# A change to a kernel

A Trainium2 kernel in raw Bass. Each change is traced through the code before it is run; then its result is given, and at the end why.

## The inputs

From the reference program:

~~~python
D_MODEL = 1024
BATCH = 1
SEQ = 256
DEPTH = 1
MEM_LEN = 256
HEAD_DIM = 64
N_HEADS = D_MODEL // HEAD_DIM
N_KV_GROUPS = 4
HEADS_PER_GROUP = N_HEADS // N_KV_GROUPS
CMP_BLOCK = 32
CMP_STRIDE = 16
SEL_BLOCK = 64
SEL_TOP_N = 16
WINDOW = 512
Q_BLOCK = 128
SEL_Q_CHUNK = 16
CONV_CH = D_MODEL
CONV_WIDTH = 31
X_HEADS = 4
X_HEAD_DIM = D_MODEL // X_HEADS
D_FF = int(math.ceil(8 * D_MODEL / 3 / 256)) * 256
REL_BUCKETS = 32
REL_MAX_DIST = 128
EPS = 1e-6
SPLIT_SIZES = (
    2 * CONV_CH,
    N_HEADS * HEAD_DIM,
    N_KV_GROUPS * HEAD_DIM,
    N_KV_GROUPS * HEAD_DIM,
    N_KV_GROUPS * HEAD_DIM,
    N_KV_GROUPS * HEAD_DIM,
    N_KV_GROUPS * HEAD_DIM,
    N_KV_GROUPS * HEAD_DIM,
    3 * N_HEADS,
    D_MODEL,
    D_MODEL,
)
N_IN = sum(SPLIT_SIZES)
SPLIT_POINTS = tuple(int(v) for v in np.cumsum(SPLIT_SIZES)[:-1])
D_MIX = D_MODEL
D_A = D_MIX // 2
D_B = D_MIX - D_A
A_GROUPS = 8
A_GROUP_DIM = D_A // A_GROUPS
CHUNK = 128
B_HEADS = 8
N_KEYS = 128
def setup_inputs(seed=0):
    out = dict(first_inputs(seed))
    for name, value in second_inputs(seed + 1).items():
        if name != "x":
            out[name + "_2"] = value
    return out
def setup_inputs(seed=0):
    import zlib
    import numpy as np
    out = dict(_drawn_inputs(seed))
    spreads = {}
    factors = {'norm_mix_g': 3.104,
     'conv_ln_g': 2.726,
     'norm_x_g': 6.649,
     'ln_v_g_2': 10.55,
     'ln_v_b_2': 9.861,
     'b_spatial_2': 10.412,
     'out_norm_a_g_2': 10.774,
     'out_norm_b_g_2': 10.305,
     'norm2_g_2': 9.936,
     'final_norm_g_2': 8.178,
     'conv_dw_b': 3.234,
     'conv_ln_b': 4.726,
     'norm_ffn_g': 4.305}
    for name, (base, spread) in spreads.items():
        noise = np.random.default_rng([zlib.crc32(name.encode()), seed]).standard_normal(out[name].shape)
        drawn = base * np.exp(spread * noise) if base else spread * noise
        out[name] = __import__('jax').numpy.asarray(drawn.astype(out[name].dtype))
    for name, factor in factors.items():
        out[name] = (out[name] * factor).astype(out[name].dtype)
    return out
~~~

## The kernel

This version passes the check below. Parts that the changes do not touch are left out, as marked.

~~~python
from contextlib import ExitStack
import math
import numpy as np
import concourse.bass as bass
from concourse import mybir
F32 = mybir.dt.float32
F32R = mybir.dt.float32r
U32 = mybir.dt.uint32
ALU = mybir.AluOpType
ACT = mybir.ActivationFunctionType
AX = mybir.AxisListType.X
# ... lines 12 to 17 stand in the diff
EPS = 1e-6
NEG = -1e30
MAX_FLOOR = -1e29
G, R, HD = 4, 4, 64
NH = G * R
CONV_W = 31
CMP_BLOCK, CMP_STRIDE = 32, 16
NCMP = (S - CMP_BLOCK) // CMP_STRIDE + 1
XH, XHD = 4, 256
FC = 22
H2, HD2 = 8, 64
PH, TOPK, NK = 8, 16, 128
NEXP = 128
# ... lines 31 to 38 stand in the diff
for _name, _n in STAGES:
    FIRST[_name] = UNITS
    UNITS += _n
(G_MIX, G_X, G_FFN, G_FINAL, G_NORM1, G_NORM2, CONV_B, CONV_LNG, CONV_LNB, G_OUT2, G_BOTH) = range(11)
def build(nc, stream, xT_d, memT_d, cols_d, dw_d, onehot_d, relb_d, pos_d, w1_d, w2_d, ident_d, iota_d,
          lnv_d, rope_d, wsT_d, bs_d, lc_d, skT_d, fg_d, out_d):
    ctx = ExitStack()
    with ctx:
        def sb(name, shape, dt=F32):
            return ctx.enter_context(nc.sbuf_tensor(name, shape, dt))
        def sem(name):
            return ctx.enter_context(nc.semaphore(name))
        raw = sb("ring_raw", [P, RING, D])
        w_hi = sb("ring_hi", [P, RING, D], F32R)
        w_lo = sb("ring_lo", [P, RING, D], F32R)
        a_hi = sb("operand_hi", [P, KC, S], F32R)
        a_lo = sb("operand_lo", [P, KC, S], F32R)
        h_hi = sb("hidden_hi", [P, 2, S], F32R)
        h_lo = sb("hidden_lo", [P, 2, S], F32R)
        arena = sb("arena", [P, P * S])
        ident = sb("ident", [P, P])
        ones = sb("ones_mean", [P, P])
        cols = sb("gain_columns", [P, 11, KC])
# ... lines 62 to 69 left out
        def at(offset, *dims):
            n = int(np.prod(dims))
            v = arena[:, offset:offset + n]
            if len(dims) == 2:
                v = v.rearrange("p (a b) -> p a b", a=dims[0])
            elif len(dims) == 3:
                v = v.rearrange("p (a b c) -> p a b c", a=dims[0], b=dims[1])
            elif len(dims) == 4:
                v = v.rearrange("p (a b c d) -> p a b c d", a=dims[0], b=dims[1], c=dims[2])
            return v
        xT = at(0, KC, S)
        hf = at(2048, KC, S)
        sq = at(4096, KC, S)
        cacc = at(6144, KC, S)
        qT = at(8192, KC, S)
        kcT, vcT, ksT, kwT = (at(10240 + 512 * n, 2, S) for n in range(4))
        vrows = at(12288, TT, 512)
# ... lines 87 to 102 stand in the diff
        mean2 = at(32546, KC, 2)
        gate = at(6144, 2, S)
        onehot = at(6144, 512)
        relb = at(6656, NH)
        brow = at(6688, 512)
        pT = at(4096, 2, 2, 384)
        pcT = at(5632, 2, S)
        xprob = at(29936, 2, 512)
        xpT = at(4096, 2, 512)
        ua, va = at(6144, TT, 512), at(7168, TT, 512)
# ... lines 113 to 143 left out
        wall = at(0, P, S)
        tile_hot = act2[:].rearrange("p q (t i) -> p q t i", t=TB)
        fin = at(0, TT, D)
# ... lines 147 to 153 stand in the diff
        unit_done = sem("unit_done")
        bank_free = [sem(f"bank_free{b}") for b in range(8)]
        act_seq, dve_seq, pool_seq = sem("act_seq"), sem("dve_seq"), sem("pool_seq")
        consts_in, const2_in, lnv_in = sem("consts_in"), sem("const2_in"), sem("lnv_in")
        x_in, mem_in = sem("x_in"), sem("mem_in")
        onehot_in = sem("onehot_in")
        w1_in = sem("w1_in")
        init = sem("init")
        norm_sq = sem("norm_sq")
# ... lines 163 to 168 left out
        opnd_hi = sem("opnd_hi")
        opnd_ready = sem("opnd_ready")
        brow_done = sem("brow_done")
# ... lines 172 to 178 stand in the diff
        scores = sem("scores")
        biased = sem("biased")
        exped = sem("exped")
        scale_ready = sem("scale_ready")
        scaled = sem("scaled")
        probsT = sem("probsT")
        attended = sem("attended")
# ... lines 186 to 190 left out
        y_ready = sem("y_ready")
# ... lines 192 to 221 left out
        ehid_ready = sem("ehid_ready")
        fin_copy = sem("fin_copy")
        fin_out = sem("fin_out")
# ... lines 225 to 232 stand in the diff
        SQUARED = [1 + KC * (k - 1) for k in range(6)]
        uses, filled, base = [0] * 8, {}, {}
        def emptied(eng, name):
            b, n = filled[name]
            eng.wait_ge(bank_free[b], n)
        block = ctx.enter_context(nc.Block())
        @block.sync
        def _(sp):
            def load(u, slot, guarded):
                if guarded:
                    sp.wait_ge(lo_ready, u - RING + 1)
                src = stream[u] if isinstance(u, int) else stream[bass.ds(u, 1)].rearrange("a p n -> p (a n)")
                sp.dma_start(raw[:, slot, :], src).then_inc(landed[slot], 16)
# ... lines 246 to 258 left out
        def _(pe):
            def take(b, name=None):
                if uses[b]:
                    pe.wait_ge(bank_free[b], uses[b])
                uses[b] += 1
                if name is not None:
                    filled[name] = (b, uses[b])
            def drained(*banks):
                for b in banks:
                    pe.wait_ge(bank_free[b], uses[b])
            def unit(u):
                pe.wait_ge(lo_ready, u + 1)
# ... lines 271 to 276 left out
            def project_cols(u, b, name=None, first=None):
                s = u % RING
                unit(u)
                take(b, name)
                for c in range(KC):
                    c0 = slice(c * P, (c + 1) * P)
                    if first is not None:
                        chunk_ready(first, c)
                    m = three(bank[b][:, 0:S], w_hi[:, s, c0], w_lo[:, s, c0], a_hi[:, c, :], a_lo[:, c, :],
                              c == 0, c == KC - 1)
                m.then_inc(unit_done, 1)
            def project_rows(u0, b, name, first=None):
                for t in range(TT):
                    take(b + t, (name, t))
                for j in range(4):
                    s = (u0 + j) % RING
                    unit(u0 + j)
                    for k in range(2):
                        c = 2 * j + k
                        if first is not None:
                            chunk_ready(first, c)
                        n0 = slice(k * 512, (k + 1) * 512)
                        for t in range(TT):
                            t0 = slice(t * P, (t + 1) * P)
                            o = bank[b + t][:, :]
                            pe.matmul(o, a_hi[:, c, t0], w_hi[:, s, n0], start=c == 0, stop=False)
                            pe.matmul(o, a_hi[:, c, t0], w_lo[:, s, n0], start=False, stop=False)
                            m = pe.matmul(o, a_lo[:, c, t0], w_hi[:, s, n0], start=False, stop=c == KC - 1)
                    m.then_inc(unit_done, 1)
            def operand(k):
                if k in FROM_PSUM:
                    drained(4, 5, 6, 7)
                else:
                    pe.wait_ge(opnd_ready, READY[k])
            def norm(k, b=3):
                take(b, ("norm", k))
                for c in range(KC):
                    pe.wait_ge(norm_sq, SQUARED[k] + c + 1 if k else 1)
                    m = pe.matmul(bank[b][:, 0:S], ones[:], sq[:, c, :], start=c == 0, stop=c == KC - 1)
                m.then_inc(norm_sum, 1)
            def norm_cols(k, b):
                take(b, ("cols", k))
                for c in range(KC):
                    pe.wait_ge(norm_sq, SQUARED[k] + c + 1)
                    for t in range(TT):
# ... lines 322 to 378 stand in the diff
                return c, slice(s * HD, (s + 1) * HD), 2 * (c // 4) + s, c // 4
            def nsa_scores(hh):
                c, r, g, gp = head(hh)
                for b, kT in enumerate((ksT, kwT)):
# ... lines 383 to 391 left out
            def nsa_transposes(hh):
# ... lines 393 to 398 left out
                for t in range(TT):
                    m = pe.transpose(bank[6 + s][0:NCMP, t * P:(t + 1) * P], prob[:, s, 768 + t * NCMP:768 + (t + 1) * NCMP], ident[:])
                m.then_inc(probsT, 1)
            def nsa_values(hh):
# ... lines 403 to 410 stand in the diff
                    v0 = slice(b * 256 + g * HD, b * 256 + (g + 1) * HD)
                    pe.matmul(o[r, 0:S], vrows[:, 0, v0], pT[:, s, b, 0:S], start=b == 0, stop=False, skip_group_check=True)
                    pe.matmul(o[r, P:S], vrows[:, 1, v0], pT[:, s, b, S:S + P], start=False, stop=False, skip_group_check=True)
# ... lines 414 to 427 stand in the diff
                m = pe.matmul(bank[0][:, 0:S], ones[:], cacc[:, c, :], start=c == 0, stop=c == KC - 1)
            m.then_inc(conv_sum, 1)
            pe.wait_ge(conv_cent, 1)
            take(1, "cvar")
# ... lines 432 to 450 left out
            drained(4, 5, 6, 7)
# ... lines 452 to 650 left out
            def expert_down(u, slot, n, par, last=False):
                pe.wait_ge(lo_ready, u + 1)
                pe.wait_ge(ehid_ready, n + 1)
                for t in range(TT):
                    t0 = slice(t * P, (t + 1) * P)
                    for half in range(2):
                        n0 = slice(half * 512, (half + 1) * 512)
# ... lines 658 to 661 left out
                m.then_inc(unit_done, 1)
# ... lines 663 to 672 left out
                    expert_down(i * RING + (u0 + k), (u0 + k) % RING, i * RING + k, k % 2)
            for n in range(NEXP - RING, NEXP):
# ... lines 675 to 707 stand in the diff
                pool.wait_ge(exped, hh + 1)
                for b in range(3):
                    for t in range(TT):
                        n0, n1 = [(0, P), (P, 384)][t] if b < 2 else (t * NCMP, (t + 1) * NCMP)
                        v = prob[:, s, 384 * b + n0:384 * b + n1]
                        ins = pool.tensor_scalar(v, v, rinv[:, s, 2 * b + t:2 * b + t + 1], 1.0, ALU.mult, ALU.mult)
                ins.then_inc(scaled, 1)
            for h in range(XH):
                pool.wait_ge(xs_rinv, h + 1)
                emptied(pool, ("xs", h))
                for t in range(TT):
                    v = xprob[:, h % 2, t * S:(t + 1) * S]
                    ins = pool.tensor_scalar(v, v, rinv[:, h % 2, t:t + 1], 1.0, ALU.mult, ALU.mult)
                ins.then_inc(xs_scaled, 1)
            pool.wait_ge(norm_sum, 3)
            for dst, src in ((wsT, wsT_d), (rope, rope_d), (bs, bs_d), (lc, lc_d), (skT, skT_d), (iota, iota_d)):
                pool.dma_start(dst, src).then_inc(const2_in, 16)
            for n in range(2):
                pool.dma_start(lnv[:, n, :], lnv_d[n:n + 1, :].to_broadcast([P, 512])).then_inc(lnv_in, 16)
# ... lines 727 to 738 left out
            pool.dma_start(fg, fg_d.to_broadcast([P, D])).then_inc(fg_in, 16)
        @block.scalar
        def _(act):
# ... lines 742 to 747 left out
            def hi_to(n):
                for u in range(rounded[0], min(n, UNITS)):
                    hi(u, u % RING)
                rounded[0] = max(rounded[0], n)
            def after(ins):
                ins.then_inc(act_seq, 1)
                seq[0] += 1
                act.wait_ge(act_seq, seq[0])
            def from_unit(u):
                hi_to(u + RING)
                act.wait_ge(unit_done, u + 1)
            def copy_cols(name, n, dst, scale=1.0, func=ACT.Copy):
                from_unit(U[name] + n)
                b, _ = filled[(name, n)]
                act.activation(dst, bank[b][:, 0:S], func, scale=scale).then_inc(bank_free[b], 1)
            def copy_rows(name, first, dst, scale=1.0, func=ACT.Copy):
                from_unit(first + 3)
                for t in range(TT):
                    b, _ = filled[(name, t)]
                    act.activation(dst[t], bank[b][:, :], func, scale=scale).then_inc(bank_free[b], 1)
            def norm(k, b=3):
                act.wait_ge(norm_sum, k + 1)
                act.activation(std[:], bank[b][:, 0:S], ACT.Sqrt, bias=eps[:, 0:1]).then_inc(bank_free[b], 1)
            def squares(c):
                act.activation(sq[:, c, :], xT[:, c, :], ACT.Square).then_inc(norm_sq, 1)
# ... lines 773 to 779 left out
            def operand(k, source, ready, first=0, scale=None):
                hi_to(FIRST_USE[k] + RING - 1)
                act.wait_ge(unit_done, FIRST_USE[k]) if FIRST_USE[k] else None
                for c in range(KC):
                    ready(c)
                    act.activation(a_hi[:, c, :], source(c), ACT.Copy, scale=1.0 if scale is None else scale(c))\
                       .then_inc(opnd_hi, 1)
            def normed_operand(k, n):
                operand(k, lambda c: hf[:, c, :], lambda c: act.wait_ge(norm_out, KC * n + c + 1))
# ... lines 789 to 801 stand in the diff
                    emptied(act, ("uconv", 2 * (j - 2)))
                b, _ = filled[("uconv", 2 * j + 1)]
# ... lines 804 to 834 stand in the diff
                for b in range(3):
                    for t in range(TT):
                        n0, n1 = [(0, P), (P, 384)][t] if b < 2 else (t * NCMP, (t + 1) * NCMP)
                        v = prob[:, s, 384 * b + n0:384 * b + n1]
# ... lines 839 to 853 stand in the diff
                act.wait_ge(conv_ln, c + 1)
                act.activation(sq[:, c, :], hf[:, c, :], ACT.Silu, bias=cols[:, CONV_LNB, c:c + 1]).then_inc(conv_act, 1)
            operand(O_CONV, lambda c: sq[:, c, :], lambda c: act.wait_ge(conv_act, c + 1))
            hi_to(U["wout"] + RING - 1)
            operand(O_Y, lambda c: hf[:, c, :], lambda c: act.wait_ge(y_ready, c + 1))
# ... lines 859 to 861 left out
            def x_exp(h):
# ... lines 863 to 866 left out
                for t in range(TT):
                    ins = act.activation(xprob[:, s, t * S:(t + 1) * S], bank[s][:, t * S:(t + 1) * S], ACT.Exp,
                                         bias=mx[:, s, t:t + 1], accum_out=sums[:, s, t:t + 1])
                ins.then_inc(bank_free[s], 1)
            hi_to(U["xo"] + RING - 1)
            x_exp(0)
            for h in range(XH):
# ... lines 874 to 879 left out
                act.activation(xpT[:, s, :], bank[2 + s][:, :], ACT.Copy).then_inc(bank_free[2 + s], 1)
                for k in range(2):
# ... lines 882 to 884 left out
                    act.activation(a_hi[:, c, :], bank[b][:, 0:S], ACT.Copy).then_inc(opnd_hi, 1)
# ... lines 886 to 1047 left out
        def _(dve):
# ... lines 1049 to 1053 left out
            def lo_to(n):
                for u in range(split_done[0], min(n, UNITS)):
                    lo(u, u % RING)
                split_done[0] = max(split_done[0], n)
            def after(ins):
                ins.then_inc(dve_seq, 1)
                seq[0] += 1
                dve.wait_ge(dve_seq, seq[0])
            def from_unit(u):
                lo_to(u + RING)
                dve.wait_ge(unit_done, u + 1)
# ... lines 1065 to 1067 left out
            def normed(n, gain, dst):
                rstd(("norm", n))
                for c in range(KC):
                    dve.scalar_tensor_tensor(dst[:, c, :], xT[:, c, :], cols[:, gain, c:c + 1], std[:], ALU.mult, ALU.mult)\
                       .then_inc(norm_out, 1)
            def scaled_rest(k, gain):
                lo_to(FIRST_USE[k] + RING - 1)
                for c in range(KC):
                    dve.wait_ge(opnd_hi, KC * k + c + 1)
                    dve.scalar_tensor_tensor(a_lo[:, c, :], xT[:, c, :], cols[:, gain, c:c + 1], a_hi[:, c, :].bitcast(F32),
                                             ALU.mult, ALU.subtract).then_inc(opnd_ready, 1)
            def operand_rest(k, source):
                lo_to(FIRST_USE[k] + RING - 1)
                h0 = KC * k
                for c in range(KC):
                    dve.wait_ge(opnd_hi, h0 + c + 1)
                    dve.tensor_tensor(a_lo[:, c, :], source(c), a_hi[:, c, :].bitcast(F32), ALU.subtract)\
                       .then_inc(opnd_ready, 1)
            def residual(name):
                for j in range(KC):
                    from_unit(U[name] + j)
                    b, _ = filled[(name, j)]
# ... lines 1090 to 1145 stand in the diff
                if hh >= 2:
                    dve.wait_ge(probsT, hh - 1)
                for b in range(2):
                    for t in range(TT):
                        n0, n1 = ((0, P), (P, 384))[t]
                        ins = dve.tensor_tensor_reduce(prob[:, s, 384 * b + n0:384 * b + n1], bank[b][:, n0:n1],
                                                       bias[:, hh, P:S] if t == 0 else bias[:, hh, 0:S], 1.0, MAX_FLOOR,
                                                       ALU.add, ALU.max, mx[:, s, 2 * b + t:2 * b + t + 1])
                    ins.then_inc(bank_free[b], 1)
                for t in range(TT):
                    j0 = CMP_BLOCK - 1 + P * (1 - t)
                    ins = dve.tensor_tensor_reduce(prob[:, s, 768 + t * NCMP:768 + (t + 1) * NCMP],
# ... lines 1158 to 1163 left out
                dve.tensor_scalar(mx[:, s, :], mx[:, s, :], -1.0, None, ALU.mult).then_inc(biased, 1)
            def nsa_scale(hh):
                s = hh % 2
                dve.wait_ge(exped, hh + 1)
                after(dve.tensor_scalar(rinv[:, s, :], sums[:, s, :], 1e-30, None, ALU.max))
# ... lines 1169 to 1195 stand in the diff
               .then_inc(bank_free[0], 1)
            emptied(dve, "cmean")
            dve.tensor_tensor(hf, cacc, cacc, ALU.mult).then_inc(conv_cent, 1)
            dve.wait_ge(conv_var, 1)
            rstd("cvar")
# ... lines 1201 to 1206 stand in the diff
                b, _ = filled[("pw", j)]
                dve.tensor_tensor(cacc[:, j, :], bank[b][:, 0:S], gcon[:, j, :], ALU.mult).then_inc(bank_free[b], 1)
# ... lines 1209 to 1217 stand in the diff
            rstd(("norm", N_X))
            for j in range(8):
                from_unit(U["xq"] + j)
                b, _ = filled[("xq", j)]
                dve.scalar_tensor_tensor(qT[:, j, :], bank[b][:, 0:S], XHD ** -0.5, std[:], ALU.mult, ALU.mult)\
                   .then_inc(bank_free[b], 1)
            def x_max(h):
# ... lines 1225 to 1227 left out
                dve.tensor_scalar(mx[:, s, 0:TT], mx[:, s, 0:TT], -1.0, None, ALU.mult).then_inc(xs_max, 1)
            lo_to(U["xo"] + RING - 1)
            x_max(0)
            for h in range(XH):
# ... lines 1232 to 1238 left out
                for k in range(2):
                    c = 2 * h + k
                    dve.wait_ge(opnd_hi, KC * O_XO + c + 1)
# ... lines 1242 to 1248 left out
            def ffn_pre(u, par):
                dve.wait_ge(unit_done, u + 1)
# ... lines 1251 to 1531 left out
            for t in range(TT):
                dve.scalar_tensor_tensor(fin[:, t, :], fin[:, t, :], sums[:, 0, t:t + 1], fg, ALU.mult, ALU.mult).then_inc(fin_out, 1)
def c_units(w):
    k, n = w.shape
    return w.reshape(KC, P, n // P, P).transpose(2, 1, 0, 3).reshape(n // P, P, D)
def r_units(w):
    return w.reshape(4, 2, P, 512).transpose(0, 2, 1, 3).reshape(4, P, D)
# ... lines 1539 to 1545 left out
def kernel(**inputs):
# ... lines 1547 to 1550 left out
    feats = np.concatenate([np.arange(h * HD, (h + 1) * HD) for h in heads])
    w = a["w_in"][0]
    cut = np.cumsum([2 * D, NH * HD] + [G * HD] * 6 + [3 * NH, D, D])
    wu, wq, wkc, wvc, wks, wvs, wkw, wvw, wg, wgc, wga = np.split(w, cut[:-1], axis=1)
    glu = np.stack([wu[:, :D].reshape(D, KC, P), wu[:, D:].reshape(D, KC, P)], axis=2).reshape(D, 2 * D)
    wg = wg.reshape(D, 3, NH)[:, [1, 2, 0]][:, :, heads].reshape(D, 3 * NH)
    gates = np.concatenate([wg, np.zeros((D, P - 3 * NH), np.float32)], axis=1)
    xkv, fin, fout = a["xkv_w"][0], a["ffn_in_w"][0], a["ffn_out_w"][0]
    F = FC * P
    fa, fb, fd = c_units(fin[:, :F]), c_units(fin[:, F:]), fout.reshape(FC, P, D)
    ffn = [fa[0], fb[0]]
    for f in range(1, FC):
        ffn += [fa[f], fb[f], fd[f - 1]]
    ffn.append(fd[FC - 1])
    w2i = a["w_in_2"][0]
# ... lines 1566 to 1574 stand in the diff
    cols = np.stack([chunks(v)[:, :, 0] for v in (
        a["norm_mix_g"][0], a["norm_x_g"][0], a["norm_ffn_g"][0], a["final_norm_g"], a["norm1_g_2"][0], a["norm2_g_2"][0],
        a["conv_dw_b"][0], a["conv_ln_g"][0], a["conv_ln_b"][0],
        np.concatenate([a["out_norm_a_g_2"][0], a["out_norm_b_g_2"][0]]))], axis=1)
# ... lines 1579 to 1583 left out
    lc = np.where(seen > 0, np.log(np.maximum(seen, 1)), NEG).astype(np.float32).reshape(TT, P, S).transpose(1, 0, 2)
    inv = (1.0 / (np.float32(10000.0) ** (np.arange(0, HD2, 2, dtype=np.float32) / np.float32(HD2)))).astype(np.float32)
    ang = np.arange(S, dtype=np.float32)[:, None] * inv[None, :]
    rope = np.stack([np.cos(ang), np.sin(ang)], axis=1).astype(np.float32).reshape(TT, P, 2, 32).transpose(1, 0, 2, 3)
# ... lines 1588 to 1594 stand in the diff
        "skT": a["sub_keys_2"][0].transpose(2, 0, 1), "fg": a["final_norm_g_2"][None, :],
    }
# ... lines 1597 to 1605 left out
~~~

## The check

Each version is built for the chip and then run in the instruction-level simulator with its race detector on. The run must end, and the outputs must be finite and agree with the reference within bounds. A version can fail by a data race, a semaphore race, a deadlock, NaN or inf, wrong values, a read of memory that it has not written, or a refusal by the build. The simulator fills memory that was never written with NaN and refuses most reads of bytes that still belong to an earlier tile.

## Change 1, to the kernel above

~~~diff
--- before.py
+++ after.py
@@ -12,6 +12,7 @@
 P = 128
 S = 256
 TT = S // P
+SHIFTS = 16
 D = 1024
 KC = D // P
 RING = 4
@@ -31,8 +32,8 @@
 EARLY = NEXP // 2
 TB = 4
 BLOCKS = S // TB
-STAGES = [("uconv", 16), ("q", 8), ("kc", 2), ("vc", 2), ("ks", 2), ("kw", 2), ("v", 4), ("gates", 1),
-          ("gconv", 8), ("gattn", 8), ("xk", 8), ("xv", 8), ("pw", 8), ("wout", 8), ("xq", 8), ("xo", 8),
+STAGES = [("xk", 8), ("xv", 8), ("kc", 2), ("vc", 2), ("uconv", 16), ("q", 8), ("ks", 2), ("kw", 2), ("gates", 1), ("v", 4),
+          ("gattn", 8), ("gconv", 8), ("pw", 8), ("wout", 8), ("xq", 8), ("xo", 8),
           ("ffn", 3 * FC), ("ua", 4), ("va", 4), ("q2", 4), ("k2", 4), ("v2", 4), ("wout2", 8),
           ("wq2", 2 * PH), ("expert_u", NEXP), ("expert_v", NEXP)]
 FIRST, UNITS = {}, 0
@@ -87,16 +88,16 @@
         gcon = at(13312, KC, S)
         gatt = at(15360, KC, S)
         bias = at(17408, NH, 384)
-        w1 = [at(17408, CMP_BLOCK, P), at(23552, CMP_BLOCK, P)]
-        z = [at(21504, CMP_BLOCK, 2, NCMP), at(22464, CMP_BLOCK, 2, NCMP)]
+        w1 = at(13312, 2, CMP_BLOCK // 2, HD)
+        z = [at(15360, G + 1, S), at(29936, G + 1, S)]
         kx = at(23552, KC, S)
         vx = at(25600, TT, D)
         vconv = at(27648, KC, CONV_W - 1 + S)
         prob = at(29936, 2, 800)
         dw = at(31536, KC, CONV_W)
         w2 = at(31784, 2, P)
-        pos = at(32040, 2, CMP_BLOCK)
-        cmid = at(32104, 2, 2 * NCMP)
+        cmid = at(32040, 2, G * NCMP)
+        posterm = at(32160, 2)
         kcmp = at(32164, 2 * NCMP)
         gates = at(32194, 3, NH, TT)
         vcmp = at(32290, 2, P)
@@ -147,7 +148,7 @@
         fsq = at(2048, TT, D)
         fg = at(4096, D)
         bank = [ctx.enter_context(nc.psum_tensor(f"bank{b}", [P, 512], F32)) for b in range(8)]
-        bias_d = nc.dram_tensor("bias_rows", [NH, P, 512], F32, kind="Internal")
+        bias_d = nc.dram_tensor("bias_rows", [NH, SHIFTS, 512], F32, kind="Internal")
         landed = [sem(f"unit_landed{s}") for s in range(RING)]
         hi_ready = sem("hi_ready")
         lo_ready = sem("lo_ready")
@@ -172,7 +173,8 @@
         brow_sb = sem("brow_sb")
         brow_out = sem("brow_out")
         bias_in = sem("bias_in")
-        z_ready = sem("z_ready")
+        z_in = sem("z_in")
+        gate_sig = sem("gate_sig")
         cmp_h = sem("cmp_h")
         cmp_o = sem("cmp_o")
         taps = sem("taps")
@@ -225,8 +227,8 @@
         fg_in = sem("fg_in")
         stored = sem("stored")
         U = FIRST
-        (O_MIX, O_MEM, O_CONV, O_Y, O_X, O_XO, O_FFN, O_2, O_MIX2, O_PEER, O_EXP) = range(11)
-        FIRST_USE = [U[n] for n in ("uconv", "xk", "pw", "wout", "xq", "xo", "ffn", "ua", "wout2", "wq2", "expert_u")]
+        (O_MEM, O_MIX, O_CONV, O_Y, O_X, O_XO, O_FFN, O_2, O_MIX2, O_PEER, O_EXP) = range(11)
+        FIRST_USE = [U[n] for n in ("xk", "kc", "pw", "wout", "xq", "xo", "ffn", "ua", "wout2", "wq2", "expert_u")]
         FROM_PSUM = (O_XO, O_MIX2)
         READY = [KC * (k + 1 - sum(f < k for f in FROM_PSUM)) for k in range(11)]
         (N_MIX, N_X, N_FFN, N_2, N_PEER) = range(5)
@@ -322,57 +324,39 @@
                         m = pe.matmul(bank[b][:, 2 * t:2 * t + 2], sq[:, c, t * P:(t + 1) * P], mean2[:, c, :],
                                       start=c == 0 and t == 0, stop=c == KC - 1, skip_group_check=True)
                 m.then_inc(col_sum, 1)
+            cj = 0
+            for n in range(8):
+                project_cols(U["xk"] + n, 4 + cj % 4, ("xk", n), O_MEM if n == 0 else None)
+                cj += 1
             pe.wait_ge(onehot_in, 32)
             take(2, "brow")
             pe.matmul(bank[2][0:NH, :], relb[0:32], onehot[0:32], start=True, stop=True).then_inc(brow_done, 1)
             pe.wait_ge(init, 2)
             norm(N_MIX)
-            operand(O_MIX)
-            cj = 0
-            for name in ("uconv", "q", "kc", "vc", "ks", "kw"):
+            project_rows(U["xv"], 0, "xv0")
+            project_rows(U["xv"] + 4, 2, "xv1")
+            for name in ("kc", "vc", "uconv", "q", "ks", "kw"):
                 for n in range(dict(STAGES)[name]):
-                    project_cols(U[name] + n, 4 + cj % 4, (name, n))
+                    project_cols(U[name] + n, 4 + cj % 4, (name, n), O_MIX if (name, n) == ("kc", 0) else None)
                     cj += 1
-            project_rows(U["v"], 0, "v")
-            u = U["gates"]
-            unit(u)
-            for t in range(TT):
-                t0 = slice(t * P, (t + 1) * P)
-                take(2 + t, ("gates", t))
-                for c in range(KC):
-                    n0 = slice(c * P, c * P + 3 * NH)
-                    o, s = bank[2 + t][:, 0:3 * NH], u % RING
-                    pe.matmul(o, a_hi[:, c, t0], w_hi[:, s, n0], start=c == 0, stop=False)
-                    pe.matmul(o, a_hi[:, c, t0], w_lo[:, s, n0], start=False, stop=False)
-                    m = pe.matmul(o, a_lo[:, c, t0], w_hi[:, s, n0], start=False, stop=c == KC - 1)
-            m.then_inc(unit_done, 1)
-            for name in ("gconv", "gattn"):
-                for n in range(8):
-                    project_cols(U[name] + n, 4 + cj % 4, (name, n))
-                    cj += 1
-            pe.wait_ge(w1_in, 16 * 12)
+            pe.wait_ge(w1_in, 16 * 9)
             for kv in range(2):
-                pe.wait_ge(z_ready, kv + 1)
+                pe.wait_ge(z_in, 64 * (kv + 1))
                 take(kv)
-                for l in range(CMP_BLOCK):
-                    m = pe.matmul(bank[kv][:, 0:2 * NCMP], w1[kv][:, l, :], z[kv][:, l, :, :].rearrange("p a b -> p (a b)"),
-                                  start=l == 0, stop=l == CMP_BLOCK - 1)
+                for l in range(CMP_BLOCK // 2):
+                    m = pe.matmul(bank[kv][0:HD, 0:(G + 1) * NCMP], w1[:, kv, l, :],
+                                  z[kv][:, :, 2 * l:2 * l + CMP_STRIDE * (NCMP - 1) + 1:CMP_STRIDE],
+                                  start=l == 0, stop=l == CMP_BLOCK // 2 - 1)
                 m.then_inc(cmp_h, 1)
             drained(0)
             take(2, "kcmp")
-            pe.matmul(bank[2][:, 0:2 * NCMP], w2[:, 0, :], cmid[:, 0, :], start=True, stop=True).then_inc(cmp_o, 1)
+            pe.matmul(bank[2][:, 0:G * NCMP], w2[0:HD, 0, :], cmid[0:HD, 0, :], start=True, stop=True).then_inc(cmp_o, 1)
             drained(1)
             take(3, "vcmp")
-            for g2 in range(2):
-                m = pe.matmul(bank[3][0:NCMP, g2 * P:(g2 + 1) * P], cmid[:, 1, g2 * NCMP:(g2 + 1) * NCMP], w2[:, 1, :],
+            for g in range(G):
+                m = pe.matmul(bank[3][0:NCMP, g * HD:(g + 1) * HD], cmid[0:HD, 1, g * NCMP:(g + 1) * NCMP], w2[0:HD, 1, 0:HD],
                               start=True, stop=True)
             m.then_inc(cmp_o, 1)
-            operand(O_MEM)
-            for n in range(8):
-                project_cols(U["xk"] + n, 4 + cj % 4, ("xk", n))
-                cj += 1
-            project_rows(U["xv"], 0, "xv0")
-            project_rows(U["xv"] + 4, 2, "xv1")
             drained(*range(8))
             def head(hh):
                 c, s = hh // 2, hh % 2
@@ -403,8 +387,8 @@
                 c, r, g, gp = head(hh)
                 s = hh % 2
                 if s == 0:
-                    take(4 + c % 2, ("o", c))
-                o = bank[4 + c % 2]
+                    take(4, ("o", c))
+                o = bank[4]
                 for name in (("pT", 0, hh), ("pT", 1, hh), ("sc", hh)):
                     emptied(pe, name)
                 for b in range(2):
@@ -414,14 +398,29 @@
                 pe.matmul(o[r, 0:S], vcmp[0:NCMP, gp, r], pcT[0:NCMP, s, :], start=False, stop=True,
                           skip_group_check=True).then_inc(attended, 1)
             nsa_scores(0)
+            u = U["gates"]
+            unit(u)
+            for t in range(TT):
+                t0 = slice(t * P, (t + 1) * P)
+                take(4 + t, ("gates", t))
+                for c in range(KC):
+                    n0 = slice(c * P, c * P + 3 * NH)
+                    o, s = bank[4 + t][:, 0:3 * NH], u % RING
+                    pe.matmul(o, a_hi[:, c, t0], w_hi[:, s, n0], start=c == 0, stop=False)
+                    pe.matmul(o, a_hi[:, c, t0], w_lo[:, s, n0], start=False, stop=False)
+                    m = pe.matmul(o, a_lo[:, c, t0], w_hi[:, s, n0], start=False, stop=c == KC - 1)
+            m.then_inc(unit_done, 1)
             nsa_scores(1)
+            project_rows(U["v"], 2, "v")
             nsa_transposes(0)
+            drained(4, 5)
             for hh in range(NH):
                 if hh + 2 < NH:
                     nsa_scores(hh + 2)
                 if hh + 1 < NH:
                     nsa_transposes(hh + 1)
                 nsa_values(hh)
+                project_cols(U["gattn"] + hh, 5, ("gate", hh))
             pe.wait_ge(taps, KC * CONV_W)
             take(0, "cmean")
             for c in range(KC):
@@ -675,33 +674,40 @@
                 expert_down(u0 + n, (u0 + n) % RING, n, n % 2, last=n == NEXP - 1)
         @block.gpsimd
         def _(pool):
+            pool.dma_start(hf, memT_d).then_inc(mem_in, 16)
             pool.dma_start(xT, xT_d).then_inc(x_in, 16)
-            pool.dma_start(ident[:], ident_d).then_inc(consts_in, 16)
-            pool.dma_start(cols[:, 0:10, :], cols_d).then_inc(consts_in, 16)
             pool.dma_start(onehot[0:32], onehot_d).then_inc(onehot_in, 16)
             pool.dma_start(relb[0:32], relb_d).then_inc(onehot_in, 16)
+            pool.dma_start(cols[:, 0:10, :], cols_d).then_inc(consts_in, 16)
+            pool.dma_start(ident[:], ident_d).then_inc(consts_in, 16)
             pool.dma_start(dw, dw_d).then_inc(consts_in, 16)
             pool.memset(ones[:], 1.0 / D).then_inc(init, 1)
             pool.memset(eps[:], EPS).then_inc(init, 1)
             pool.memset(vconv[:, :, 0:CONV_W - 1], 0.0).then_inc(init, 1)
-            for w in (w1[0], w1[1], w2):
-                pool.memset(w, 0.0).then_inc(pool_seq, 1)
-            pool.wait_ge(pool_seq, 3)
             for kv in range(2):
-                for half in range(2):
-                    r = slice(half * HD, (half + 1) * HD)
-                    pool.dma_start(w1[kv][r, :, r], w1_d[kv]).then_inc(w1_in, 16)
-                    pool.dma_start(w2[r, kv, r], w2_d[kv]).then_inc(w1_in, 16)
-                    pool.dma_start(pos[r, kv, :], pos_d[kv]).then_inc(w1_in, 16)
+                pool.memset(z[kv][:, G, :], 0.0).then_inc(pool_seq, 1)
             emptied(pool, "brow")
             pool.wait_ge(brow_sb, 1)
-            pool.dma_start(bias_d.ap(), brow[0:NH].unsqueeze(1).to_broadcast([NH, P, 512])).then_inc(brow_out, 16)
+            pool.dma_start(bias_d.ap(), brow[0:NH].unsqueeze(1).to_broadcast([NH, SHIFTS, 512])).then_inc(brow_out, 16)
+            pool.wait_ge(pool_seq, 2)
+            pool.dma_start(w2[0:HD, 0, 0:HD], w2_d[0]).then_inc(w1_in, 16)
+            pool.dma_start(w2[0:HD, 0, HD:P], w2_d[0]).then_inc(w1_in, 16)
+            pool.dma_start(w2[0:HD, 1, 0:HD], w2_d[1]).then_inc(w1_in, 16)
+            for kv in range(2):
+                pool.dma_start(z[kv][0:HD, G, 0:CMP_BLOCK], pos_d[kv]).then_inc(w1_in, 16)
+                pool.dma_start(z[kv][HD:P, G, 0:CMP_BLOCK - 1], pos_d[kv][:, 1:CMP_BLOCK]).then_inc(w1_in, 16)
+                pool.dma_start(w1[:, kv, :, :].rearrange("p a b -> p (a b)"), w1_d[kv]).then_inc(w1_in, 16)
+            for kv, (name, src) in enumerate((("kc", kcT), ("vc", vcT))):
+                for j in range(2):
+                    emptied(pool, (name, j))
+                for odd in range(2):
+                    r = slice(odd * HD, (odd + 1) * HD)
+                    pool.dma_start(z[kv][0:HD, odd:G:2, :], src[r, :, :]).then_inc(z_in, 16)
+                    pool.dma_start(z[kv][HD:P, odd:G:2, 0:S - 1], src[r, :, 1:S]).then_inc(z_in, 16)
             pool.wait_ge(brow_out, 16)
-            pool.wait_ge(opnd_ready, READY[O_MIX])
-            pool.dma_start(hf, memT_d).then_inc(mem_in, 16)
-            pool.wait_ge(cmp_o, 2)
-            for h in range(NH):
-                pool.dma_start(bias[:, h, :], bass.AP(bias_d, h * P * 512 + P - 1, [[511, P], [1, 384]])).then_inc(bias_in, 16)
+            for p0 in range(0, P, SHIFTS):
+                rows = bass.AP(bias_d, P - 1 - p0, [[511, SHIFTS], [SHIFTS * 512, NH], [1, 384]])
+                pool.dma_start(bias[p0:p0 + SHIFTS, :, :], rows).then_inc(bias_in, 16)
             for hh in range(NH):
                 s = hh % 2
                 pool.wait_ge(scale_ready, hh + 1)
@@ -789,13 +795,22 @@
             def row_std(v, n):
                 act.wait_ge(stat_ready, n)
                 act.activation(v, v, ACT.Sqrt, bias=eps[:, 0:1]).then_inc(stat_std, 1)
-            hi_to(RING)
+            operand(O_MEM, lambda c: hf[:, c, :], lambda c: act.wait_ge(mem_in, 16))
+            act.wait_ge(x_in, 16)
+            act.activation(sq, xT, ACT.Square).then_inc(norm_sq, 1)
+            for j in range(8):
+                copy_cols("xk", j, kx[:, j, :])
             act.wait_ge(brow_done, 1)
             act.activation(brow[0:NH, 0:S], bank[2][0:NH, 0:S], ACT.Copy).then_inc(bank_free[2], 1)
             act.wait_ge(init, 2)
             norm(N_MIX)
+            for half in range(2):
+                copy_rows(f"xv{half}", U["xv"] + 4 * half, [vx[:, t, half * 512:(half + 1) * 512] for t in range(TT)])
             act.wait_ge(consts_in, 48)
             normed_operand(O_MIX, 0)
+            for name, dst in (("kc", kcT), ("vc", vcT)):
+                for j in range(2):
+                    copy_cols(name, j, dst[:, j, :])
             for j in range(KC):
                 from_unit(U["uconv"] + 2 * j + 1)
                 if j >= 2:
@@ -804,31 +819,23 @@
                 act.activation(act2[:, j % 2, :], bank[b][:, 0:S], ACT.Sigmoid).then_inc(bank_free[b], 1)
             for j in range(8):
                 copy_cols("q", j, qT[:, j, :], scale=HD ** -0.5)
-            for name, dst in (("kc", kcT), ("vc", vcT), ("ks", ksT), ("kw", kwT)):
+            for name, dst in (("ks", ksT), ("kw", kwT)):
                 for j in range(2):
                     copy_cols(name, j, dst[:, j, :])
-            copy_rows("v", U["v"], [vrows[:, t, :] for t in range(TT)])
-            from_unit(U["gates"])
-            for t in range(TT):
-                b, _ = filled[("gates", t)]
-                act.activation(gates[:, :, :, t], bank[b][:, 0:3 * NH].rearrange("p (b h) -> p b h", b=3), ACT.Sigmoid)\
-                   .then_inc(bank_free[b], 1)
-            for name, dst in (("gconv", gcon), ("gattn", gatt)):
-                for j in range(8):
-                    copy_cols(name, j, dst[:, j, :], func=ACT.Sigmoid)
             for kv in range(2):
                 act.wait_ge(cmp_h, kv + 1)
-                act.activation(cmid[:, kv, :], bank[kv][:, 0:2 * NCMP], ACT.Silu).then_inc(bank_free[kv], 1)
+                after(act.activation(posterm[0:HD, kv:kv + 1], bank[kv][0:HD, G * NCMP:G * NCMP + 1], ACT.Copy))
+                act.activation(cmid[0:HD, kv, :], bank[kv][0:HD, 0:G * NCMP], ACT.Silu, bias=posterm[0:HD, kv:kv + 1])\
+                   .then_inc(bank_free[kv], 1)
             act.wait_ge(cmp_o, 1)
-            act.activation(kcmp, bank[2][:, 0:2 * NCMP], ACT.Copy).then_inc(bank_free[2], 1)
+            for odd in range(2):
+                r = slice(odd * HD, (odd + 1) * HD)
+                k4 = bank[2][r, 0:G * NCMP].rearrange("p (a o n) -> p a o n", a=2, o=2)[:, :, odd, :]
+                ins = act.activation(kcmp[r, :].rearrange("p (a n) -> p a n", a=2), k4, ACT.Copy)
+            ins.then_inc(bank_free[2], 1)
             act.wait_ge(cmp_o, 2)
             act.activation(vcmp[0:NCMP], bank[3][0:NCMP, 0:2 * P].rearrange("p (a b) -> p a b", a=2), ACT.Copy)\
                .then_inc(bank_free[3], 1)
-            operand(O_MEM, lambda c: hf[:, c, :], lambda c: act.wait_ge(mem_in, 16))
-            for j in range(8):
-                copy_cols("xk", j, kx[:, j, :])
-            for half in range(2):
-                copy_rows(f"xv{half}", U["xv"] + 4 * half, [vx[:, t, half * 512:(half + 1) * 512] for t in range(TT)])
             def nsa_exp(hh):
                 s = hh % 2
                 act.wait_ge(biased, hh + 1)
@@ -839,15 +846,35 @@
                         k = 2 * b + t
                         ins = act.activation(v, v, ACT.Exp, bias=mx[:, s, k:k + 1], accum_out=sums[:, s, k:k + 1])
                 ins.then_inc(exped, 1)
+            from_unit(U["gates"])
+            for t in range(TT):
+                b, _ = filled[("gates", t)]
+                act.activation(gates[:, :, :, t], bank[b][:, 0:3 * NH].rearrange("p (b h) -> p b h", b=3), ACT.Sigmoid)\
+                   .then_inc(bank_free[b], 1)
             nsa_exp(0)
+            hi_to(U["v"] + RING)
             nsa_exp(1)
+            copy_rows("v", U["v"], [vrows[:, t, :] for t in range(TT)])
+            def gate_copy(n):
+                act.wait_ge(unit_done, U["gattn"] + n + 1)
+                dst = gatt[:, n, :] if n < KC else gcon[:, n - KC, :]
+                act.activation(dst, bank[5][:, 0:S], ACT.Copy).then_inc(bank_free[5], 1)
             for hh in range(NH):
+                s = hh % 2
                 act.wait_ge(probsT, hh + 1)
                 if hh >= 2:
                     act.wait_ge(attended, hh - 1)
-                act.activation(pT[:, hh % 2, 0, :], bank[2][:, 0:384], ACT.Copy).then_inc(bank_free[2], 1)
+                act.activation(pT[:, s, 0, :], bank[2][:, 0:384], ACT.Copy).then_inc(bank_free[2], 1)
+                act.activation(pT[:, s, 1, :], bank[3][:, 0:384], ACT.Copy).then_inc(bank_free[3], 1)
+                act.activation(pcT[0:NCMP, s, :], bank[6 + s][0:NCMP, 0:S], ACT.Copy).then_inc(bank_free[6 + s], 1)
+                if hh:
+                    gate_copy(hh - 1)
+                hi_to(U["gattn"] + hh + RING)
                 if hh + 2 < NH:
                     nsa_exp(hh + 2)
+            gate_copy(NH - 1)
+            for v in (gatt, gcon):
+                act.activation(v, v, ACT.Sigmoid).then_inc(gate_sig, 1)
             act.wait_ge(conv_var, 1)
             act.activation(std[:], bank[1][:, 0:S], ACT.Sqrt, bias=eps[:, 0:1]).then_inc(bank_free[1], 1)
             for c in range(KC):
@@ -1090,56 +1117,47 @@
                     dve.tensor_tensor(xT[:, j, :], bank[b][:, 0:S], xT[:, j, :], ALU.add).then_inc(bank_free[b], 1)
                 for j in range(KC):
                     emptied(dve, (name, j))
-            dve.wait_ge(x_in, 16)
-            dve.tensor_tensor(sq, xT, xT, ALU.mult).then_inc(norm_sq, 1)
-            lo_to(RING - 1)
+            operand_rest(O_MEM, lambda c: hf[:, c, :])
             dve.wait_ge(onehot_in, 32)
             dve.memset(brow[0:NH, S:2 * S], NEG).then_inc(brow_sb, 1)
             dve.wait_ge(consts_in, 48)
-            normed(N_MIX, G_MIX, hf)
-            operand_rest(O_MIX, lambda c: hf[:, c, :])
             dve.tensor_tensor(cols[:, G_BOTH, :], cols[:, G_FINAL, :], cols[:, G_NORM1, :], ALU.mult)
             dve.memset(mean2[:, :, 0], 1.0 / D)
             dve.scalar_tensor_tensor(mean2[:, :, 1], cols[:, G_FINAL, :], 1.0 / D, cols[:, G_FINAL, :], ALU.mult, ALU.mult)
+            lo_to(U["xv"] + RING)
+            normed(N_MIX, G_MIX, hf)
+            operand_rest(O_MIX, lambda c: hf[:, c, :])
             dve.wait_ge(init, 3)
-            for j in range(KC):
-                from_unit(U["uconv"] + 2 * j + 1)
+            dve.wait_ge(brow_out, 16)
+            def glu(j):
+                dve.wait_ge(unit_done, U["uconv"] + 2 * j + 2)
                 emptied(dve, ("uconv", 2 * j + 1))
                 b, _ = filled[("uconv", 2 * j)]
                 dve.tensor_tensor(vconv[:, j, CONV_W - 1:], bank[b][:, 0:S], act2[:, j % 2, :], ALU.mult)\
                    .then_inc(bank_free[b], 1)
-            for j in range(KC):
                 emptied(dve, ("uconv", 2 * j))
-            dve.wait_ge(brow_out, 16)
             def tap(n):
-                k, c = n // KC, n % KC
+                pair, k, c = n // (2 * CONV_W), n // 2 % CONV_W, n % 2
+                c += 2 * pair
                 v, w = vconv[:, c, k:k + S], dw[:, c, k:k + 1]
                 if k == 0:
                     ins = dve.tensor_scalar(cacc[:, c, :], v, w, cols[:, CONV_B, c:c + 1], ALU.mult, ALU.add)
                 else:
-                    dve.wait_ge(taps, n - KC + 1)
+                    dve.wait_ge(taps, n - 1)
                     ins = dve.scalar_tensor_tensor(cacc[:, c, :], v, w, cacc[:, c, :], ALU.mult, ALU.add)
                 ins.then_inc(taps, 1)
-            first, last = U["q"], U["pw"]
-            for u in range(first, last):
-                if u == U["v"]:
-                    for kv, (name, off) in enumerate((("kc", 10240), ("vc", 10752))):
-                        for j in range(2):
-                            emptied(dve, (name, j))
-                        if kv == 0:
-                            dve.wait_ge(w1_in, 16 * 12)
-                        blocks = bass.AP(arena, off, [[P * S, P], [1, CMP_BLOCK], [S, 2], [CMP_STRIDE, NCMP]])
-                        dve.tensor_tensor(z[kv], blocks, pos[:, kv, :].unsqueeze(2).unsqueeze(3)
-                                          .to_broadcast([P, CMP_BLOCK, 2, NCMP]), ALU.add).then_inc(z_ready, 1)
-                if u == U["xk"]:
-                    operand_rest(O_MEM, lambda c: hf[:, c, :])
+            tapped = [0]
+            def some_taps(count):
+                for n in range(tapped[0], min(tapped[0] + count, KC * CONV_W)):
+                    tap(n)
+                tapped[0] = min(tapped[0] + count, KC * CONV_W)
+            for u in range(U["kc"], U["gates"]):
                 lo_to(u + RING)
-                for n in range(KC * CONV_W * (u - first) // (last - first), KC * CONV_W * (u + 1 - first) // (last - first)):
-                    tap(n)
-            for t in range(TT):
-                emptied(dve, ("gates", t))
-            emptied(dve, ("gattn", 7))
-            dve.wait_ge(bias_in, 16 * NH)
+                j = u - U["uconv"] - 2
+                if 0 <= j < 2 * KC and j % 2 == 0:
+                    glu(j // 2)
+                if u >= U["uconv"] + 4:
+                    some_taps(3)
             def nsa_bias(hh):
                 s = hh % 2
                 dve.wait_ge(scores, hh + 1)
@@ -1169,27 +1187,37 @@
                 after(dve.reciprocal(rinv[:, s, :], rinv[:, s, :]))
                 r3 = rinv[:, s, :].rearrange("p (b t) -> p b t", b=3)
                 dve.tensor_tensor(r3, r3, gates[:, :, hh, :], ALU.mult).then_inc(scale_ready, 1)
-            def nsa_gated(c):
+            def nsa_out(c):
                 dve.wait_ge(attended, 2 * c + 2)
                 b, _ = filled[("o", c)]
-                dve.tensor_tensor(gatt[:, c, :], bank[b][:, 0:S], gatt[:, c, :], ALU.mult).then_inc(bank_free[b], 1)
+                dve.tensor_copy(qT[:, c, :], bank[b][:, 0:S]).then_inc(bank_free[b], 1)
+            lo_to(U["gates"] + RING)
+            dve.wait_ge(bias_in, 16 * (P // SHIFTS))
             nsa_bias(0)
+            some_taps(2)
+            lo_to(U["v"] + RING)
+            nsa_bias(1)
+            for t in range(TT):
+                emptied(dve, ("gates", t))
             nsa_scale(0)
-            nsa_bias(1)
+            some_taps(2)
+            lo_to(U["v"] + 1 + RING)
+            nsa_scale(1)
+            for j in range(2, 4):
+                some_taps(3)
+                lo_to(U["v"] + j + RING)
             for hh in range(NH):
-                s = hh % 2
-                if hh + 1 < NH:
-                    nsa_scale(hh + 1)
-                dve.wait_ge(probsT, hh + 1)
-                if hh >= 2:
-                    dve.wait_ge(attended, hh - 1)
-                dve.tensor_copy(pcT[0:NCMP, s, :], bank[6 + s][0:NCMP, 0:S]).then_inc(bank_free[6 + s], 1)
-                dve.tensor_copy(pT[:, s, 1, :], bank[3][:, 0:384]).then_inc(bank_free[3], 1)
                 if hh + 2 < NH:
                     nsa_bias(hh + 2)
-                if s == 0 and hh:
-                    nsa_gated(hh // 2 - 1)
-            nsa_gated(KC - 1)
+                if hh and hh % 2 == 0:
+                    nsa_out(hh // 2 - 1)
+                lo_to(U["gattn"] + hh + RING)
+                some_taps(2)
+                if hh + 2 < NH:
+                    nsa_scale(hh + 2)
+                some_taps(4)
+            some_taps(KC * CONV_W)
+            nsa_out(KC - 1)
             dve.wait_ge(conv_sum, 1)
             dve.wait_ge(taps, KC * CONV_W)
             dve.tensor_tensor(cacc, cacc, bank[0][:, 0:S].unsqueeze(1).to_broadcast([P, KC, S]), ALU.subtract)\
@@ -1201,6 +1229,8 @@
             for c in range(KC):
                 dve.scalar_tensor_tensor(hf[:, c, :], cacc[:, c, :], cols[:, CONV_LNG, c:c + 1], std[:], ALU.mult, ALU.mult)\
                    .then_inc(conv_ln, 1)
+            dve.wait_ge(gate_sig, 2)
+            dve.tensor_tensor(qT, qT, gatt, ALU.mult)
             operand_rest(O_CONV, lambda c: sq[:, c, :])
             for j in range(KC):
                 from_unit(U["pw"] + j) if j < KC - 1 else (lo_to(U["wout"] + RING - 1), dve.wait_ge(unit_done, U["wout"]))
@@ -1209,9 +1239,7 @@
                 emptied(dve, ("pw", j))
                 if j == 0:
                     dve.wait_ge(conv_act, KC)
-                    emptied(dve, ("o", KC - 1))
-                    emptied(dve, ("o", KC - 2))
-                dve.tensor_tensor(hf[:, j, :], cacc[:, j, :], gatt[:, j, :], ALU.add).then_inc(y_ready, 1)
+                dve.tensor_tensor(hf[:, j, :], cacc[:, j, :], qT[:, j, :], ALU.add).then_inc(y_ready, 1)
             operand_rest(O_Y, lambda c: hf[:, c, :])
             residual("wout")
             scaled_rest(O_X, G_X)
@@ -1566,9 +1594,9 @@
     eu = a["expert_u_2"][0].reshape(NEXP, P, KC, P).transpose(0, 3, 2, 1).reshape(NEXP, P, D)
     ev = a["expert_v_2"][0].reshape(NEXP, P, D)
     stream = np.concatenate([
-        c_units(glu), c_units(wq[:, feats]), c_units(wkc), c_units(wvc), c_units(wks), c_units(wkw),
-        r_units(np.concatenate([wvs, wvw], axis=1)), c_units(gates), c_units(wgc[:, feats]), c_units(wga[:, feats]),
-        c_units(xkv[:, :D]), r_units(xkv[:, D:D + 512]), r_units(xkv[:, D + 512:]),
+        c_units(xkv[:, :D]), r_units(xkv[:, D:D + 512]), r_units(xkv[:, D + 512:]), c_units(wkc), c_units(wvc),
+        c_units(glu), c_units(wq[:, feats]), c_units(wks), c_units(wkw), c_units(gates),
+        r_units(np.concatenate([wvs, wvw], axis=1)), c_units(wga[:, feats]), c_units(wgc[:, feats]),
         c_units(a["conv_pw_w"][0][:, feats]), c_units(a["w_out"][0][feats]), c_units(a["xq_w"][0]), c_units(a["xo_w"][0]),
         np.stack(ffn)] + [r_units(w2i[:, 512 * n:512 * (n + 1)]) for n in range(5)] + [
         c_units(a["w_out_2"][0]), c_units(a["w_query_2"][0]), eu, ev])
@@ -1588,7 +1616,7 @@
     host = {
         "stream": stream, "xT": chunks(a["x"][0].T), "memT": chunks(a["mem"][0].T), "cols": cols,
         "dw": chunks(a["conv_dw_w"][0].T), "onehot": onehot, "relb": a["rel_bias"][:, heads],
-        "pos": a["cmp_pos"][0].transpose(0, 2, 1), "w1": a["cmp_w1"][0].transpose(0, 2, 1, 3), "w2": a["cmp_w2"][0],
+        "pos": a["cmp_pos"][0].transpose(0, 2, 1), "w1": a["cmp_w1"][0].reshape(2, CMP_BLOCK // 2, P, HD).transpose(0, 2, 1, 3).reshape(2, P, -1), "w2": a["cmp_w2"][0],
         "ident": np.eye(P, dtype=np.float32), "iota": np.tile(np.arange(P, dtype=np.float32), (P, 1)),
         "lnv": np.stack([a["ln_v_g_2"][0], a["ln_v_b_2"][0]]), "rope": rope,
         "wsT": a["w_spatial_2"][0].transpose(2, 0, 1), "bs": a["b_spatial_2"][0].T, "lc": lc,
~~~

### Trace

1. Hunks in order.
 - SHIFTS=16.
 - STAGES reordered: xk 0-7, xv 8-15, kc 16-17, vc 18-19, uconv 20-35, q 36-43, ks 44-45, kw 46-47, gates 48, v 49-52, gattn 53-60, gconv 61-68, pw 69.
 - Arena: `w1`, `z`, `cmid` move or reshape, `posterm` is new, `pos` goes.
 - `bias_d` shrinks. `z_in` and `gate_sig` replace `z_ready`. Operand order swaps to O_MEM, O_MIX.
 - PE: xk and xv first, compression with K=128 pairs, gates and v inside the head prologue, one gate projection per head in bank 5, `o` in bank 4 only.
 - Pool: memT first, shifted z copies by DMA, bias in 8 DMAs.
 - ACT: Square, posterm, all pT/pcT copies, `gate_copy`, then two in-place Sigmoids.
 - DVE: glu and taps interleaved, `nsa_out` into qT, product with gatt after `gate_sig`.
 - Host: stream order and w1 layout.

2. Arena in floats. w1 has 2*16*64=2048: 13312-15360 (under gcon). z[0] has 5*256=1280: 15360-16640 (under gatt). z[1] is 29936-31216 (under prob, 29936-31536). cmid has 120: 32040-32160. posterm ends at 32162, before kcmp at 32164. bias is 17408-23552, clear of kx at 23552. Are gatt, gcon or prob written before PE ends with w1 and z? Their writers follow scores or gate projections, which PE issues after `drained(*range(8))`, and of those banks 0 and 1 free only after `cmp_h`. Closed.

3. Unwritten bytes in z? The upper half lacks column 255. For l=15 the slice is 30:255:16, whose last index is 254. Row G is memset, `pool_seq` 2 is awaited, then pos lands in 0:32 and 0:31. Column 0 of block G is index 2l, giving pos[2l] and pos[2l+1]. `G*NCMP`=60 is that column, so posterm is right.

4. Compression layout. w1 reshaped (2,16,128,64) puts the even l on partitions 0-63 and the odd l on 64-127, matching z at t and t+1. Group g=2j+odd matches `odd:G:2`. The kcmp view (a o n) takes g=2a+odd, and vcmp column g*64 is gp,r. Values agree. The moving operand is [128,5,15] against a [64,75] output: equal counts, and the builder's shape test is not printed.

5. `w1_in`: 3+2*3=9 DMAs, and the wait is 16*9, the total. `bias_in` has 8 DMAs and waits 128, the total. Row p0+q reads offset 127-p0+511q, the old shift.

6. `z_in`: pool issues for kv=0 four DMAs `.then_inc(z_in, 16)`, then waits only `emptied(pool, ("vc", j))`, then issues four more on the same semaphore. PE does `pe.wait_ge(z_in, 64 * (kv + 1))`. For kv=0 the threshold is 64 of a final 128. Does anything hold kv=1's DMAs until kv=0's have landed? No pool wait names z_in, and the vc banks are freed by ACT copies that do not depend on z. Each DMA gives its 16 as separate engine increments. The Trainium skill's DMA page says that two DMAs in flight on one semaphore let a later one's early increments fill the count, and that one queue does not order completion. So 48 from kv=0 plus part of its fourth plus increments of kv=1 can reach 64. PE would then read z[0] while a copy is unfinished. PE comes here only after uconv, q, ks and kw, so data is likely present, but that is timing, not an order. This is a real finding.

7. Operand swap. O_MEM reads hf after `mem_in`. DVE waits all `opnd_hi` before `normed` rewrites hf. O_MIX waits unit_done 16, when all xk/xv are done. READY indices keep their form.

8. Startup progress. DVE `lo_to(12)` needs hi 11, which ACT makes in `copy_rows("xv0")` after its norm. PE's norm follows xk and brow and needs lo only to 7. ACT's hi_to(19) for xv1 needs units to 14, for which DVE's `operand_rest` lo_to(19) gives lo. No cycle.

9. Taps. glu(j) runs at u=22+2j and taps start at u=24 with 3 each. Tap 62 (channels 2,3) is met at u=44, after glu(3) at u=28. `taps` ≥ n-1 covers tap n-2, the same channel. cacc over brow: `brow_out` 16 is awaited. All 248 are reached by the final `some_taps`.

10. Head loop, hh=0. PE scores(2) needs banks 0,1 from bias(1) and bank 6 from ACT's pcT copy; transposes(1) needs scale(1), done; values(0); gate unit 53 in bank 5. hh=7: DVE bias(9), lo_to(64) needs unit 59 done (iteration 6) and hi 63, made by ACT's hi_to(64). hh=15: lo_to(72) needs unit 67, done in iteration 14. `take(4,("o",c))` waits nsa_out(c-1), which DVE issues after bias(2c+2), whose scores precede values(2c). No cycle. rinv parity is guarded through probsT and scaled.

11. Gate sigmoids. `gate_copy(n-1)` is ordered before `gate_copy(n)`, because PE's take(5) waits bank_free[5]. But `gate_copy(15)` writes gcon[7], then ACT issues Sigmoid on gatt, then Sigmoid on gcon, with no wait on bank_free[5]. Is ACT's read of gcon[7] ordered? Only by issue, with one instruction between. The Trainium skill's VectorE page reports one intervening op hiding such staleness for VectorE, and tells of a stale read on ScalarE too. The printed code waits on `conv_act` for ACT's own writes of sq. So this is a second unordered pair, later in the kernel.

12. DVE qT[7]: written by nsa_out(7), then the wait on "cmean", a later DVE instruction, stands before the product. `qT` is read in the y addition after waits on later DVE bank_free increments.

13. Weighing. Values, space and progress hold. Two faults of ordering remain: the partial count on z_in, and the last gate copy against its Sigmoid. The wait on `z_in` 64 is met first and can be satisfied by different sets of increments, so the forecast is a semaphore race; a plain data race report over gcon is the next likely form.

Verdict before the run: it fails with a semaphore race (chance of passing: 15 in 100).

### Result

The version failed with a semaphore race.

~~~text
SemaphoreRace: PE (I-1295) waits for semaphore $139 z_in >= 64, which can be met by Pool (I-6233) (incremented it to 16), Pool (I-6234) (incremented it to 32), Pool (I-6235) (incremented it to 48), Pool (I-6236) (incremented it to 64) and also by Pool (I-6239) (incremented it to 80), Pool (I-6240) (incremented it to 96), Pool (I-6241) (incremented it to 112), Pool (I-6242) (incremented it to 128): on hardware the wait may pass after either.
~~~

## Trying a fix

Step 6 found this: PE I-1295's `z_in` >= 64 is meant for Pool I-6233 to I-6236, yet I-6239 to I-6242 can fill it. Pool must hold the second four until the first land. Step 11's unordered last `gate_copy` also needs a wait.

~~~diff
--- before.py
+++ after.py
@@ -699,4 +699,6 @@
                 pool.dma_start(w1[:, kv, :, :].rearrange("p a b -> p (a b)"), w1_d[kv]).then_inc(w1_in, 16)
             for kv, (name, src) in enumerate((("kc", kcT), ("vc", vcT))):
+                if kv:
+                    pool.wait_ge(z_in, 64)
                 for j in range(2):
                     emptied(pool, (name, j))
@@ -874,4 +876,5 @@
                     nsa_exp(hh + 2)
             gate_copy(NH - 1)
+            emptied(act, ("gate", NH - 1))
             for v in (gatt, gcon):
                 act.activation(v, v, ACT.Sigmoid).then_inc(gate_sig, 1)
~~~

When Pool waits for 64, only the first four copies have been issued, so every later increment follows the ones PE counts. The copies depend on no later Pool work, so no cycle arises. On ACT, the wait for bank 5 orders the copy into `gcon[7]` before its Sigmoid; PE has already recorded that bank use. No semaphore or space is added. A fault hidden behind the first message, such as an access-pattern refusal or a second race, remains the main risk. Chance of passing: 77 in 100.

The patched version passed the check.

The run confirms that the patched version passes; it was not run on a chip. The Pool wait cures the count on `z_in` but adds more order than needed: the vc copies can no longer overlap the kc ones. So "Pool must hold the second four" is too strong, since a semaphore per group would also do. The hunk with `emptied(act, ("gate", NH - 1))` was not tested alone and is not proven necessary.

## Why change 1 failed

An increment that a wait does not count is safe if it is ordered after the wait or after the increments counted; the vc copies were ordered after neither. That is the rule behind the message, and the Trainium skill's DMA page gives its ground. Before the change DVE built both halves of `z` in order, one `z_ready` increment each.

A chip is exposed too: PE could read z[0] before its bytes arrive.

The trace in hindsight. The forecast was right, and step 6 decided it.

Step 11's pair is unordered in the printed code, but no run showed it to be the second fault that step 13 counts: the first run stopped at `z_in`, and no run had the Pool wait without the wait on ACT. The patched version does not have it, since `emptied(act, ("gate", NH - 1))` now stands before both Sigmoids.

Step 4's doubt about the builder's shape test is settled by the pass, for the build only. Step 10 leans on left-out lines for which banks `nsa_scores` and `nsa_transposes` take.

To carry over. When one semaphore serves several groups of DMA increments, check each wait below the final total: unless the increments that it does not count are ordered after the wait or after those that it counts, the count can be met by the wrong ones. A wait between the groups or a semaphore per group removes that.
